# A change to a kernel

A Trainium2 kernel in Tile. Each change is traced through the code before it is run; then its result is given, and at the end why.

## The inputs

From the reference program:

~~~python
D_MODEL = 1024
BATCH = 1
SEQ = 256
DEPTH = 1
CHUNK = 64
Q_BLOCK = 128
SSD_INNER = D_MODEL // 2
SSD_HEAD_DIM = 64
SSD_HEADS = SSD_INNER // SSD_HEAD_DIM
SSD_GROUPS = 2
SSD_STATE = 128
SSD_CONV = 4
SSD_BC = SSD_GROUPS * SSD_STATE
XBC_DIM = SSD_INNER + 2 * SSD_BC
MLA_V = 64
MLA_HEADS = (D_MODEL - SSD_INNER) // MLA_V
MLA_NOPE = 64
MLA_ROPE = 32
Q_LORA = 384
KV_LORA = 256
ROPE_BASE = 10000.0
MIX_WIDTH = SSD_INNER + MLA_HEADS * MLA_V
OFF_Z = 0
OFF_XBC = OFF_Z + SSD_INNER
OFF_DT = OFF_XBC + XBC_DIM
OFF_QA = OFF_DT + SSD_HEADS
OFF_KVA = OFF_QA + Q_LORA
OFF_KR = OFF_KVA + KV_LORA
IN_COLS = OFF_KR + MLA_ROPE
N_EXPERTS = 32
TOP_K = 4
D_FF_EXPERT = 1024
SWIGLU_LIMIT = 7.0
SWIGLU_ALPHA = 1.702
MOE_BLOCK = 256
NORM_EPS = 1e-6
MAX_STREAM_OFFSET = 16384
kernel_name = 'hybrid_ssd_mla_moe_stream_block'
~~~

The reference program's inputs, by name, type and shape:

~~~text
x: float32 [1, 256, 1024]
c: float32 [1, 1024]
positions: int32 [1, 256]
w_ada: float32 [1, 1024, 6144]
b_ada: float32 [1, 6144]
pre_mix_norm: float32 [1, 1024]
w_in: float32 [1, 1024, 2216]
conv_w: float32 [1, 4, 1024]
conv_b: float32 [1, 1024]
dt_bias: float32 [1, 8]
a_log: float32 [1, 8]
d_skip: float32 [1, 8]
ssd_norm: float32 [1, 512]
q_a_norm: float32 [1, 384]
w_q_up: float32 [1, 384, 768]
kv_a_norm: float32 [1, 256]
w_kv_up: float32 [1, 256, 1024]
mla_norm: float32 [1, 512]
w_out: float32 [1, 1024, 1024]
post_mix_norm: float32 [1, 1024]
pre_ffn_norm: float32 [1, 1024]
w_router: float32 [1, 1024, 32]
b_router: float32 [1, 32]
w_gate_up: float32 [1, 32, 1024, 2048]
b_gate_up: float32 [1, 32, 2048]
w_down: float32 [1, 32, 1024, 1024]
b_down: float32 [1, 32, 1024]
post_ffn_norm: float32 [1, 1024]
~~~

## The kernel

This version passes the check below. Parts that the changes do not touch are left out, as marked.

~~~python
import math
from contextlib import ExitStack
import numpy as np
import concourse.bass as bass
import concourse.tile as tile
from concourse import mybir
F32 = mybir.dt.float32
F32R = mybir.dt.float32r
BF = mybir.dt.bfloat16
I32 = mybir.dt.int32
U32 = mybir.dt.uint32
AF = mybir.ActivationFunctionType
OP = mybir.AluOpType
AX = mybir.AxisListType
PSUM = bass.MemoryType.PSUM
D = 1024
S = 256
P = 128
TT = S // P
KT = D // P
CHUNK = 64
NE = 32
# ... lines 23 to 37 left out
def constants():
    c = np.zeros((P, IDW + CEND), np.float32)
    i = np.arange(P)
    same = (i[:, None] // CHUNK) == (i[None, :] // CHUNK)
# ... lines 42 to 49 left out
    for t in range(TT):
        c[:, CQ + 2 * t + t] = i < CHUNK
        c[:, CK + 2 * t + t] = np.where(i >= CHUNK, -BIG, 0.0)
    c[:, CE : CE + NE] = np.arange(NE)[None, :]
    return c.base
# ... lines 55 to 60 stand in the diff
    def __init__(self, alloc, tags):
        self.alloc, self.free, self.todo, self.held = alloc, list(tags), [], {}
        self.idle, self.pairs, self.want_small = {"x0"}, [], 0
    def want(self, name, load, pair=False):
        self.want_small += not pair
        self.todo.append((name, load, pair))
    def side(self, load):
        self.todo.append((None, load, None))
    def pump(self):
        while self.todo:
            name, load, pair = self.todo[0]
            if name is not None and not (self.pairs if pair else self.free):
# ... lines 73 to 77 left out
            if not pair:
                self.want_small -= 1
            tag = (self.pairs if pair else self.free).pop(0)
# ... lines 81 to 86 left out
    def join(self, *tags):
        self.idle.update(tags)
        for t in tags:
            i = HALF[t][0]
            if all(u in self.idle for u in PAIRS[i]):
                self.idle -= set(PAIRS[i])
                self.pairs.append(i)
    def take(self, name):
        return self.held[name][0]
    def done(self, name):
        self.add(self.held.pop(name)[1])
    def add(self, *tags):
        for t in tags:
            if isinstance(t, int):
                self.pairs.append(t)
            elif self.want_small and t[0] == "w":
                self.free.append(t)
# ... lines 104 to 106 left out
def body(ctx, tc, a, out, ne=NE):
    nc = tc.nc
    V, A, G, T, SP = nc.vector, nc.scalar, nc.gpsimd, nc.tensor, nc.sync
    sb = ctx.enter_context(tc.tile_pool(name="sb", bufs=1))
    whole = {}
    def tl(shape, name, tag=None, dt=F32):
        tag = tag or name
        if tag not in HALF:
            return sb.tile(shape, dt, tag=tag, name=name)
        i, j = HALF[tag]
        if i not in whole:
            whole[i] = pair(i, "".join(PAIRS[i]))
        return part_of(whole[i], j, shape)
    def pair(i, name, dt=F32):
        whole[i] = sb.tile([P, 4096], dt, tag=f"pair{i}", name=name)
        return whole[i]
# ... lines 123 to 128 left out
    def buffer(name, tag):
        return sb.tile([P, 4096], F32, tag=f"pair{tag}", name=name) if isinstance(tag, int) else tl([P, 2048], name, tag)
# ... lines 131 to 134 left out
    SP.dma_start(early[E_C : E_C + 8, :], a["c"].rearrange("b (k q) -> (b k) q", q=P))
    SP.dma_start(early[E_PM : E_PM + 8, :], a["pre_mix_norm"].rearrange("l (k q) -> (l k) q", q=P))
    SP.dma_start(early[E_B1 : E_B1 + 16, :], a["b_ada"][:, 0:2048].rearrange("l (k q) -> (l k) q", q=P))
# ... lines 138 to 140 left out
    x = tl([P, TT, D], "x")
    for t in range(TT):
        SP.dma_start(x[:, t, :], a["x"].rearrange("b (t p) d -> p (b t) d", p=P)[:, t, :])
# ... lines 144 to 147 left out
    v1, v2, v3 = (tl([P, 2048], f"v{i}", f"v{i}") for i in (1, 2, 3))
    badd = v1[:, 1536:2048]
    V.memset(badd, 0.0)
    brt = tl([P, NE], "brt")
    wr = v2[:, 1792:2048].rearrange("p (k e) -> p k e", k=KT)
    bgr = tl([P, 4, P], "bgr")
    g1b = tl([P, D], "g1b")
    small = []
    def side(dst, src):
        small.append((dst, src))
# ... lines 158 to 162 left out
    for r, src, n in ((0, a["b_ada"][:, 3072:5120], 8), (8, a["pre_ffn_norm"], 4)):
        side(prm2[r : r + n, :], src.rearrange("l (k q) -> (l k) q", q=2 * P))
    rows(R_QA, a["q_a_norm"], 3)
    rows(R_KA, a["kv_a_norm"], 2)
    rows(R_SN, a["ssd_norm"], 4)
# ... lines 168 to 174 stand in the diff
    side(bgr.rearrange("p r q -> p (r q)"), a["b_gate_up"].rearrange("l e (m q) -> (l e m) q", q=4 * P))
    side(g1b, a["post_mix_norm"].to_broadcast([P, D]))
    st_ = Stream(buffer, [f"w{j}" for j in range(RING)])
    w_ada = a["w_ada"].rearrange("l (k p) c -> p (l k) c", p=P)
    w_adh = a["w_ada"].rearrange("l (k p) (s h c) -> p (l k) s h c", p=P, h=2, c=512)
# ... lines 180 to 185 left out
    def ld(view, src):
        def f(t):
            SP.dma_start(view(t), src)
        return f
    def want_mod(h, ks):
        for k0 in ks:
            def f(t, k0=k0):
                tv = t.rearrange("p (k s c) -> p k s c", k=2, s=2)
                for s in range(2):
                    SP.dma_start(tv[:, :, s, :], w_adh[:, k0 : k0 + 2, s, h, :])
            st_.want(f"mod{h}{k0}", f)
    def halves(t):
        return t.rearrange("p (k c) -> p k c", k=2)
# ... lines 199 to 204 left out
    def ld_nat(k0):
        def f(t):
            tv = natv(t)
            SP.dma_start(tv[:, :, 0:392], w_in[:, k0 : k0 + 2, 1536:1928])
            SP.dma_start(tv[:, :, 392:424], w_in[:, k0 : k0 + 2, 2184:2216])
            SP.dma_start(tv[:, :, 424:680], w_in[:, k0 : k0 + 2, 1928:2184])
        return f
    def some(n):
        for _ in range(min(n, len(small))):
            dst, src = small.pop(0)
            def f(dst=dst, src=src):
                tc.keep_in_program_order(SP.dma_start(dst, src))
            st_.side(f)
    want_mod(0, (0, 2, 4, 6))
    for q in range(4):
        st_.want(f"xbc{2 * q}", ld(halves, w_in[:, 2 * q : 2 * q + 2, 512:1536]))
        if q < 2:
            want_mod(1, (4 * q,))
        st_.want(f"nat{2 * q}", ld_nat(2 * q))
        if q < 2:
            want_mod(1, (4 * q + 2,))
    some(8)
    for k0 in range(0, KT, 4):
        st_.want(f"z{k0}", ld(zv, w_in[:, k0 : k0 + 4, 0:512]))
# ... lines 229 to 231 left out
    st_.want("wq0", ld(qv, w_q[:, 0:2, :]))
    some(4)
    st_.want("wkv", ld(halves, w_kv))
    some(2)
    def want_wo(*ks):
        for k0 in ks:
# ... lines 238 to 246 stand in the diff
        SP.dma_start(t[:, 0:D], a["post_ffn_norm"].to_broadcast([P, D]))
        SP.dma_start(t[0:NE, D : 2 * D], a["b_down"].rearrange("l e d -> (l e) d"))
    def ld_last(ch):
        def f(t):
            def go(j, r0, n, c0, w):
                SP.dma_start(halfv(t)[:, 4 * j + r0 : 4 * j + r0 + n, c0 : c0 + w], w_dn[ne - 1][:, j, r0 : r0 + n, 512 * ch + c0 : 512 * ch + c0 + w])
            for c0, w in ((0, 256), (256, 256)) if ch else ((0, 512),):
                go(0, 0, 4, c0, w)
                if c0 == 0:
                    go(1, 0, 4, c0, w)
                else:
                    go(1, 0, 2, c0, w)
                    go(1, 2, 2, c0, w)
        return f
    def halfv(t):
        return t.rearrange("p (f c) -> p f c", f=FT)
# ... lines 263 to 268 stand in the diff
            st_.want(f"dn{e}_{j}", ld(lambda t: t, w_dn[e][:, j].rearrange("p r c -> p (r c)")) if e < ne - 1 else ld_last(j), True)
    st_.pump()
    ones = tl([P, P], "ones")
    V.memset(ones, 1.0)
    onesb = tl([P, P], "onesb", dt=BF)
    V.memset(onesb, 1.0)
    epsc = tl([P, 1], "epsc")
    V.memset(epsc, EPS)
    epsw = tl([P, 1], "epsw")
    halfpi = tl([P, 1], "halfpi")
# ... lines 279 to 284 stand in the diff
    cnt = tl([1, NE], "cnt", dt=I32)
    md2 = tl([P, 2, KT], "md2")
    def d_of(q):
        return slice(256 * (q // 2) + q % 2, 256 * (q // 2) + 256, 2)
# ... lines 289 to 292 left out
        A.activation(m, ss, AF.Sqrt, bias=epsc, scale=1.0 / width)
# ... lines 294 to 297 left out
    with ExitStack() as fc:
        ps = fc.enter_context(tc.tile_pool(name="ps", bufs=1, space=PSUM))
        turn = {}
        def bank(name, tag="A"):
            return ps.tile([P, 512], F32, tag=tag, name=name, bufs={"A": 4, "B": 2, "Z": 2}[tag])
# ... lines 303 to 306 left out
        def evac(dst, src, eng=None):
# ... lines 308 to 312 left out
            else:
                A.copy(dst, src)
        def transpose_rows(src, nk, evac_fn, tag, first=0):
            for k0 in range(first, nk, 2):
                b = bank("tr", tag)
                bv = b.rearrange("p (k t q) -> p k t q", k=2, t=TT)
                n = min(2, nk - k0)
                for k in range(n):
                    for t in range(TT):
                        T.transpose(bv[:, k, t, :], src[:, t, (k0 + k) * P : (k0 + k + 1) * P], ident)
                evac_fn(k0, n, b)
        pt = bank("pt", "B")
        T.transpose(pt[:, :E_END], early, ident[:E_END, :E_END])
        prE = tl([P, E_END], "prE")
# ... lines 327 to 333 stand in the diff
        ang = tl([P, TT, 16], "ang")
        for t in range(TT):
            V.tensor_scalar(ang[:, t, :], freq, pos[:, t : t + 1], None, op0=OP.mult)
        MAGIC = 1.5 * 2.0**23
        kk = tl([P, TT, 16], "kk")
        V.tensor_scalar(kk, ang, 1.0 / (2 * math.pi), MAGIC, op0=OP.mult, op1=OP.add)
        V.tensor_scalar(kk, kk, MAGIC, None, op0=OP.subtract)
        rest = 2 * math.pi
        for j, bits in enumerate((7, 9, 11, 24)):
# ... lines 343 to 349 left out
        V.tensor_scalar(ang, ang, 0.5, None, op0=OP.mult)
# ... lines 351 to 354 left out
        A.activation(ch_, ang, AF.Sin, bias=halfpi, scale=-1.0)
        cos = tl([P, TT, 16], "cos")
        sin = tl([P, TT, 16], "sin")
        V.scalar_tensor_tensor(sin, sh_, 2.0, ch_, op0=OP.mult, op1=OP.mult)
        V.scalar_tensor_tensor(cos, sh_, -2.0, sh_, op0=OP.mult, op1=OP.mult)
        V.tensor_scalar(cos, cos, 1.0, None, op0=OP.add)
        ssx = tl([P, TT], "ssx")
        xn = tl([P, TT, D], "xn", "f0")
        for t in range(TT):
            A.activation(xn[:, t, :], x[:, t, :], AF.Square, accum_out=ssx[:, t : t + 1])
        rx = rstd_of(ssx, TT, D, "rx")
        for t in range(TT):
            A.activation(xn[:, t, :], x[:, t, :], AF.Copy, scale=rx[:, t : t + 1])
        hT = tl([P, KT, S], "hT", "f1")
        hThl = pair(4, "hThl", F32R)
        hTh, hTl = (part_of(hThl, j, [P, KT, S]) for j in range(2))
        transpose_rows(xn, KT, lambda k0, n, b: evac(hT[:, k0 : k0 + n, :].rearrange("p k s -> p (k s)"), b[:, : n * S], "a"), "A")
        def split(w, i, n=2048, eng=V, parts=1, heng=A, own=None):
            t = pair(i, "whl", F32R)
            hi = t[:, :n] if own is None else tl([P, 2048], "whi", own, F32R)[:, :n]
            lo = t[:, 2048 : 2048 + n]
            for i in range(parts):
                sl = slice(i * n // parts, (i + 1) * n // parts)
                if heng is A:
                    A.copy(hi[:, sl], w[:, sl])
                else:
                    tc.keep_in_program_order(heng.tensor_copy(hi[:, sl], w[:, sl]))
                eng.tensor_tensor(lo[:, sl], w[:, sl], hi[:, sl], op=OP.subtract)
            return hi, lo
# ... lines 384 to 387 left out
        a1 = tl([P, KT], "a1")
        sel = tl([P, 2], "sel")
        V.memset(sel, 0.0)
        for g in range(4):
# ... lines 392 to 398 stand in the diff
            for k0 in range(0, KT, 2):
                w = st_.take(f"mod{h}{k0}").rearrange("p (k s c) -> p k s c", k=2, s=2)
                for k in range(2):
                    for s in range(2):
                        o = 64 * k + 32 * s
                        T.matmul(b[o : o + 32, :], crep[:, k0 + k, :], w[:, k, s, :], start=k0 == 0, stop=k0 == KT - 2)
# ... lines 405 to 411 stand in the diff
            half = two([P, 2, 4], "mh")
            ksl = slice(4 * h, 4 * h + 4)
            V.tensor_tensor(half, mc[:, 8 * h : 8 * h + 8].rearrange("p (k s) -> p s k", s=2),
                            prE[:, E_B1 : E_B1 + 16].rearrange("p (s k) -> p s k", s=2)[:, :, ksl], op=OP.add)
# ... lines 416 to 430 stand in the diff
                for ct in range(8):
                    mm3(pa[ct // 2][:, ct % 2, :], [v[:, k, ct * P : (ct + 1) * P] for v in w], (hTh[:, k0 + k, :], hTl[:, k0 + k, :]),
                        k0 + k == 0 and ct % 2 == 0, k0 + k == KT - 1, skip_group_check=True)
        def split_nat(q):
            w = [natv(v) for v in split(st_.take(f"nat{2 * q}"), 7, 1360, eng=G)]
            st_.done(f"nat{2 * q}")
            return w
        def in_nat(q, w):
            k0 = 2 * q
            for k in (0, 1):
                for t in range(TT):
                    h = [v[:, k0 + k, t * P : (t + 1) * P] for v in (hTh, hTl)]
# ... lines 443 to 460 stand in the diff
            in_nat(q, wn)
        pt = pn[1][:, 424 : 424 + R_ALL]
        T.transpose(pt[:, :R_END], prm[:R_END, :], ident[:R_END, :R_END])
        for r in range(2):
# ... lines 465 to 468 left out
        qk = pair(7, "qk")
        qkn = part_of(qk, 0, [P, TT, QL + KVL])
        for t in range(TT):
            V.tensor_copy(qkn[:, t, :QL], pn[t][:, 8 : 8 + QL])
            A.copy(qkn[:, t, QL:], pn[2][:, t * 256 : t * 256 + 256])
# ... lines 474 to 480 left out
        ordered = tc.manual_schedule(engines={mybir.EngineType.PE})
# ... lines 482 to 490 left out
        def gate_in(k0):
            zc = zv(st_.take(f"z{k0 - k0 % 4}"))[:, k0 % 4 : k0 % 4 + 2, :]
            if k0 % 4 == 0:
                zts[0] = pair(5 + k0 // 4, "zt", F32R)
            zt = part_of(zts[0], k0 // 2 % 2, [P, 2, 2, 512])
            A.copy(zt[:, 0], zc)
            G.tensor_tensor(zt[:, 1], zc, zt[:, 0], op=OP.subtract)
            if k0 % 4 == 2:
                st_.done(f"z{k0 - 2}")
            for k in range(2):
                for t in range(TT):
                    mm3(pz[t], [v[:, k0 + k, t * P : (t + 1) * P] for v in (hTh, hTl)], [zt[:, j, k, :] for j in range(2)], k0 + k == 0, k0 + k == KT - 1)
            if k0 == KT - 2:
# ... lines 504 to 506 left out
        def rope(dst, src, t, n, cos, sin):
# ... lines 508 to 510 left out
            for m, (o, by) in enumerate(((0, cb), (16, sb_), (16, cb), (0, sb_))):
                V.tensor_tensor(ts_[m], src[:, :, o : o + 16], by, op=OP.mult)
            V.tensor_tensor(dst[:, :, 0:16], ts_[0], ts_[1], op=OP.subtract)
# ... lines 514 to 516 left out
        def q_up(t, h):
            wq0 = st_.take("wq0")
# ... lines 519 to 522 left out
            bv = b[:, :384].rearrange("p (h c) -> p h c", h=4)
            hsl = slice(4 * h, 4 * h + 4)
            A.activation(qn[:, t, hsl, 0:96], bv, AF.Copy, scale=rq[:, t : t + 1])
            rope(qn[:, t, hsl, 64:96], qn[:, t, hsl, 64:96], t, 4, cos, sin)
            if t + h == 2:
                st_.done("wq0")
        def kv_up(t, h):
            wkv = halves(st_.take("wkv"))
# ... lines 531 to 533 left out
            bv = b.rearrange("p (h c) -> p h c", h=4)
            A.activation(kn[:, t, 4 * h : 4 * h + 4, 0:64], bv[:, :, 0:64], AF.Copy, scale=rkv[:, t : t + 1])
            A.activation(vn[:, t, h * 256 : h * 256 + 256].rearrange("p (h c) -> p h c", h=4), bv[:, :, 64:128], AF.Copy, scale=rkv[:, t : t + 1])
            if t + h == 2:
                st_.done("wkv")
# ... lines 539 to 545 stand in the diff
            for h in range(2):
                sl = slice(1024 * h, 1024 * h + 1024)
                if k == 0:
                    tc.keep_in_program_order(V.tensor_scalar(w[:, sl], w[:, sl], crep[:, k, 0:1], None, op0=OP.mult))
                else:
                    tc.keep_in_program_order(V.scalar_tensor_tensor(part_sum[0][:, sl], w[:, sl], crep[:, k, 0:1], part_sum[0][:, sl], op0=OP.mult, op1=OP.add))
            if k == 0:
                part_sum[0] = w
            else:
                st_.done(f"ada1{k}")
        def ada(n=1):
            for _ in range(min(n, len(rows_left))):
# ... lines 558 to 574 stand in the diff
        xc = tl([P, 8, S], "xc", "f1")
        def conv(ct):
            xb = pa[ct // 2][:, ct % 2, :]
            A.activation(xc[:, ct, :], xb, AF.Identity, bias=col(R_CB + ct), scale=col(R_CW + 24 + ct))
            for j in range(3):
                s = 3 - j
                V.scalar_tensor_tensor(xc[:, ct, s:], xb[:, : S - s], col(R_CW + 8 * j + ct), xc[:, ct, s:], op0=OP.mult, op1=OP.add)
# ... lines 582 to 597 left out
        qkx = pair(6, "qkx")
# ... lines 599 to 609 left out
        G.tensor_scalar(e2, ev, 2.0, None, op0=OP.add)
        V.reciprocal(e2, e2)
        G.tensor_scalar(av, av, -1.0, None, op0=OP.mult)
        G.tensor_scalar(dtv, dtv, 0.0, None, op0=OP.max)
        G.tensor_tensor(ev, ev, e2, op=OP.mult)
        G.tensor_tensor(e2, ev, ev, op=OP.mult)
        pl = tl([P, TT, NH], "pl")
        G.tensor_scalar(pl, e2, 2.0 / 17, 2.0 / 15, op0=OP.mult, op1=OP.add)
        for j in (13, 11, 9, 7, 5, 3, 1):
            G.tensor_tensor(pl, pl, e2, op=OP.mult)
            G.tensor_scalar(pl, pl, 2.0 / j, None, op0=OP.add)
        G.tensor_tensor(pl, pl, ev, op=OP.mult)
        G.tensor_tensor(dtv, dtv, pl, op=OP.add)
        da = tl([P, TT, NH], "da")
        G.tensor_tensor(da, dtv, av[:, None, :].to_broadcast([P, TT, NH]), op=OP.mult)
# ... lines 625 to 645 left out
        qkt = pair(7, "qkt")
        qT, kT = (part_of(qkt, j, [P, NH, S]) for j in range(2))
        def qk_tr(h0):
            for src, dst in ((qn, qT), (kn, kT)):
                b = bank("qkt")
                bv = b.rearrange("p (h t q) -> p h t q", h=2, t=TT)
                for h in range(2):
                    for t in range(TT):
                        T.transpose(bv[:AUG, h, t, :], src[:, t, h0 + h, :], ident)
                evac(dst[:AUG, h0 : h0 + 2, :].rearrange("p h s -> p (h s)"), b[:AUG, :])
        onxs = pair(6, "onxs")
        onx = onxs[:, 0:2048]
        on = onx[:, 0:1024].rearrange("p (t c) -> p t c", t=TT)
# ... lines 659 to 661 left out
        at, prs = [], {}
        def score(i):
# ... lines 664 to 666 left out
            bv = b.rearrange("p (h k) -> p h k", h=per)
            for h in range(per):
                T.matmul(bv[:, h, :], qT[:AUG, h0 + h, t * P : (t + 1) * P], kT[:AUG, h0 + h, 0:kl], start=True, stop=True)
            mx = two([P, 4], "mx")
            V.tensor_reduce(mx[:, :per], bv, axis=AX.X, op=OP.max)
            V.tensor_scalar(mx[:, :per], mx[:, :per], -SCALE, None, op0=OP.mult)
            pr = two([P, 512], "pr")
            for h in range(per):
                A.activation(pr[:, h * kl : (h + 1) * kl], bv[:, h, :], AF.Exp, bias=mx[:, h : h + 1], scale=SCALE,
# ... lines 676 to 704 left out
        def sums_of_da():
            b = bank("cs", "B")
            for m, by in enumerate((ublk, cst[:, CB : CB + P])):
                T.matmul(b[:, 16 * m : 16 * m + 16], by, da.rearrange("p t h -> p (t h)"), start=True, stop=True)
# ... lines 709 to 712 left out
            V.tensor_tensor(dte, csa[:, 16:32].rearrange("p (t h) -> p t h", t=TT), cs, op=OP.subtract)
# ... lines 714 to 724 left out
        y = v2[:, 0:1024].rearrange("p (t c) -> p t c", t=TT)
        def xc_tr(ct):
            b = bank("xt", "B")
            bv = b.rearrange("p (t c q) -> p t c q", t=TT, c=2)
            for c in range(2):
                for t in range(TT):
                    T.transpose(bv[:, t, c, :], xc[:, ct + c, t * P : (t + 1) * P], ident)
            bf = b.rearrange("p (t c) -> p t c", t=TT)
            evac(xs[:, :, ct * P : ct * P + 256] if ct < 4 else bn, bf)
            if ct == 2:
                for t in range(TT):
                    V.tensor_tensor(xdt[:, t], heads(xs[:, t, :]), hb(dtv[:, t, :]), op=OP.mult)
                    G.tensor_tensor(xw[:, t], xdt[:, t], hb(dte[:, t, :]), op=OP.mult)
                for t in range(TT):
                    G.tensor_tensor(heads(y[:, t, :]), heads(xs[:, t, :]), hb(hd[:, 2, :]), op=OP.mult)
        cbs = tl([P, TT, 2, P], "cbs")
        def cb():
            b = bank("cb", "B")
            for t in range(TT):
                for g in range(2):
                    ts_ = slice(t * P, (t + 1) * P)
                    T.matmul(b[:, (2 * t + g) * P : (2 * t + g + 1) * P], xc[:, 4 + g, ts_], xc[:, 6 + g, ts_], start=True, stop=True)
            evac(cbs.rearrange("p t g l -> p (t g l)"), b)
        st = []
        def state(c):
# ... lines 750 to 755 left out
            bv = heads(b)
            if c == 0:
                A.copy(pv, bv)
            else:
                V.tensor_tensor(pv, st[-1], hb(dec[:, c - 1, :]), op=OP.mult)
                V.tensor_tensor(pv, pv, bv, op=OP.add)
            st.append(pv)
        def y_off(t):
# ... lines 764 to 775 left out
            G.tensor_tensor(yv[o:], yv[o:], tmp[o:], op=OP.add)
        mds = {}
        def decay(t, h0):
            md = (two([P, 512], "md") if t == 0 else onx[:, 1024 + 128 * h0 : 1536 + 128 * h0]).rearrange("p (h l) -> p h l", h=4)
            b = bank("rr", "B")
            bv = b.rearrange("p (h l) -> p h l", h=4)
            for h in range(4):
                T.matmul(bv[:, h, :], da[:, t, h0 + h : h0 + h + 1].to_broadcast([P, P]), ublk, start=True, stop=True)
            for h in range(4):
                V.scalar_tensor_tensor(md[:, h, :], bv[:, h, :], cs[:, t, h0 + h : h0 + h + 1], cst[:, CM : CM + P],
                                       op0=OP.subtract, op1=OP.add)
            A.activation(md, md, AF.Exp)
            V.tensor_tensor(md, md, cbs[:, t, h0 // 4, None, :].to_broadcast([P, 4, P]), op=OP.mult)
# ... lines 789 to 798 left out
        mix = pair(7, "mix", F32R)
        mixl, mixh = (part_of(mix, j, [P, KT, S]) for j in range(2))
        def ev_mix(off, r):
            def f(k0, n, b):
                for k in range(n):
                    h, bk = mixh[:, off + k0 + k, :], b[:, k * S : (k + 1) * S]
                    A.activation(h, bk, AF.Copy, scale=col(r + k0 + k))
                    V.scalar_tensor_tensor(mixl[:, off + k0 + k, :], bk, col(r + k0 + k), h, op0=OP.mult, op1=OP.subtract)
            return f
        wo, pm = {}, []
        def part(k, i, own=None):
            wo[k] = [halves(v) for v in split(st_.take(f"wo{k}"), i, parts=4, eng=G, heng=G if k >= 4 else A, own=own)]
            st_.done(f"wo{k}")
# ... lines 812 to 815 left out
        tiles = [(t, h) for t in range(TT) for h in range(2)]
        def spread(dst, r, j):
            for h in range(2):
                b = bank("bc", "Z")
                T.matmul(b, ones[32 * (j + h) : 32 * (j + h) + 1, :], ms[r][32 * (j + h) : 32 * (j + h) + 1, :], start=True, stop=True)
                V.tensor_tensor(dst[:, h * 512 : h * 512 + 512], b, dst[:, h * 512 : h * 512 + 512], op=OP.mult)
        s2, a2 = md2[:, 0, :], md2[:, 1, :]
        wra = tl([P, KT, NE], "wra")
        def columns():
            b2 = prT[:, R_B2 : R_B2 + 16].rearrange("p (r h q) -> p r h q", r=2, h=2)
            for r in range(2):
# ... lines 827 to 834 stand in the diff
            sw = tl([P, KT, NE], "sw", "prm")
            V.tensor_tensor(sw, wr, s2[:, :, None].to_broadcast([P, KT, NE]), op=OP.mult)
            sr = tl([P, NE], "sr", "ro1_0")
            V.tensor_reduce(sr, sw.rearrange("p k e -> p e k"), axis=AX.X, op=OP.add)
            b = bank("br", "Z")
            T.matmul(b[:, :NE], ones, sr, start=True, stop=True)
            V.tensor_tensor(brt, b[:, :NE], brt, op=OP.add)
# ... lines 842 to 847 left out
        def half_logits(src, h, tag, eng):
# ... lines 849 to 853 left out
            def use(dst):
                for q in range(4):
                    T.matmul(dst[:, :NE], xq[:, q * P : (q + 1) * P], wra[:, 4 * h + q, :], start=h + q == 0, stop=h * q == 3)
# ... lines 857 to 878 left out
        ada()
        score(1)
        ada()
        ada()
        ada()
# ... lines 884 to 899 left out
        ada()
# ... lines 901 to 908 left out
        ada()
        score(5)
        flip[0] = 0
        turn_p(4)
        values(3)
        part(6, 5)
        decay(0, 4)
        values(4)
# ... lines 917 to 923 stand in the diff
        ro = rstd_of(sso, TT, 512, "ro")
        V.tensor_scalar(on[:, 0, :], on[:, 0, :], ro[:, 0 : 1], None, op0=OP.mult)
        ada()
        V.tensor_scalar(on[:, 1, :], on[:, 1, :], ro[:, 1 : 2], None, op0=OP.mult)
        ada()
        y_diag(0)
        transpose_rows(on, 4, ev_mix(4, R_MN), "A")
        pm += [bank(f"pm{j}") for j in range(4)]
        y_diag(1)
        proj(*tiles[1], (4, 5))
        flip[0] = 0
# ... lines 935 to 947 stand in the diff
                V.tensor_scalar(y[:, t, g * 256 : g * 256 + 256], y[:, t, g * 256 : g * 256 + 256], ry[:, 2 * t + g : 2 * t + g + 1], None, op0=OP.mult)
        spread(g1b, 0, 0)
        proj(*tiles[3], (6, 7))
        columns()
        proj(*tiles[0], (6, 7))
# ... lines 953 to 955 left out
        st_.add(5)
# ... lines 957 to 960 left out
        lg = tl([P, TT, NE], "lg")
# ... lines 962 to 964 left out
        eq = tl([P, TT, NE, 4], "eq", "pt0")
        mskb = tl([P, TT, NE], "mskb", dt=BF)
        def rstd2(ss, r):
            V.tensor_scalar(ss[:, 0:1], ss[:, 0:1], 1.0 / D, EPS, op0=OP.mult, op1=OP.add)
            A.activation(r, ss[:, 1:2], AF.Sqrt, bias=ss[:, 0:1], scale=1.0 / D)
            V.reciprocal(r, r)
        def mixed(t, h):
            sl = slice(h * 512, h * 512 + 512)
            A.activation(scr, pm[2 * t + h], AF.Square, accum_out=ssm[:, t, h : h + 1])
            V.tensor_tensor(pgs[t][:, sl], pm[2 * t + h], g1b[:, sl], op=OP.mult)
        def residual(t):
            rm = tl([P, 1], f"rm{t}")
            rstd2(ssm[:, t, :], rm)
            for h in range(2):
                sl = slice(h * 512, h * 512 + 512)
                V.scalar_tensor_tensor(x[:, t, sl], pgs[t][:, sl], rm, x[:, t, sl], op0=OP.mult, op1=OP.add)
                A.activation(scr, x[:, t, sl], AF.Square, accum_out=ss2[:, t, h : h + 1])
            rstd2(ss2[:, t, :], r2[:, t : t + 1])
        def logits(t):
            V.scalar_tensor_tensor(lg[:, t, :], pl[t][:, :NE], r2[:, t : t + 1], brt, op0=OP.mult, op1=OP.add)
        def chosen(t):
# ... lines 986 to 988 left out
            V.tensor_tensor(eq[:, t], cst[:, CE : CE + NE, None].to_broadcast([P, NE, 4]), ixf[:, t, None, :].to_broadcast([P, NE, 4]), op=OP.is_equal)
            with nc.allow_low_precision(reason="zeros and ones"):
                V.tensor_reduce(mskb[:, t, :], eq[:, t], axis=AX.X, op=OP.add)
        def rank(t):
            b = bank(f"rk{t}")
            if t:
                T.matmul(b[:, :NE], onesb, mskb[:, 0, :], start=True, stop=False)
            T.matmul(b[:, :NE], ltb, mskb[:, t, :], start=t == 0, stop=True)
            V.scalar_tensor_tensor(rkp[:, t, :], b[:, :NE], 1.0, mskb[:, t, :], op0=OP.add, op1=OP.mult)
# ... lines 998 to 1003 left out
        st_.add(4, 6, 7)
        pl = [bank(f"pl{t}") for t in range(TT)]
        use = [half_logits(x[:, 0, :], h, f"md{h}", "av"[h]) for h in range(2)]
# ... lines 1007 to 1011 left out
        use = [half_logits(x[:, 1, :], h, f"pr{h}", "va"[h]) for h in range(2)]
# ... lines 1013 to 1015 left out
        st_.add(8)
# ... lines 1017 to 1020 left out
        pc_ = bank("ct")
        for t in range(TT):
            T.matmul(pc_[0:1, 0:NE], onesb[:, 0:1], mskb[:, t, :], start=t == 0, stop=t == TT - 1)
        tc.keep_in_program_order(V.tensor_copy(cnt, pc_[0:1, 0:NE]))
    mp = ctx.enter_context(tc.tile_pool(name="mp", bufs=1, space=PSUM))
    acc = tl([P, TT, D], "acc", "f1")
    iota = cst[:, CIO : CIO + CAP]
    def gather(e):
# ... lines 1029 to 1031 left out
        pg = mp.tile([P, 512], F32, tag="sm", name="pg")
# ... lines 1033 to 1036 left out
        A.copy(xg, pg)
        return xg
    def gathered(e, xg):
        pg = mp.tile([P, 4, 2, CAP], F32, tag="sm", name="pgt")
        for q in range(4):
            T.transpose(pg[:, q].rearrange("p h s -> p (h s)"), xg[:, d_of(q)], ident)
        xT = tl([P, KT, CAP], "xT", f"pr{e % 2}")
        V.tensor_tensor(xT.rearrange("p (h q) s -> p q h s", h=2), pg, a2.rearrange("p (h q) -> p q h", h=2)[:, :, :, None].to_broadcast([P, 4, 2, CAP]), op=OP.mult)
        V.tensor_tensor(xT, xT, s2[:, :, None].to_broadcast([P, KT, CAP]), op=OP.add)
        return xT
    def halves_of_up():
        return [mp.tile([P, 512], F32, tag="gu", name="gu", bufs=2) for _ in range(2)]
    def up(gu, xT, ws, ks):
        for k in ks:
            for h in range(2):
                for g in range(2):
                    T.matmul(gu[h][64 * g : 64 * g + 64, :], xT[:, k, :], ws(k)[:, g * 1024 + h * 512 : g * 1024 + h * 512 + 512],
                             start=k == 0, stop=k == KT - 1)
    def up_out(gu, tag, copy=V.tensor_copy):
        gs = [tl([P, 512], f"gs{h}", (tag, "md0")[h]) for h in range(2)]
        A.copy(gs[0], gu[0])
        copy(gs[1], gu[1])
        return gs
    def rows_of(c):
        return slice(c, 512, 4)
    def act(e, gs, parts=1):
        tp = [mp.tile([P, 4, 2, CAP], F32, tag="tp", name="tp", bufs=2) for _ in range(2)]
# ... lines 1064 to 1066 left out
        bv = biasT[:, e * 16 : e * 16 + 16].rearrange("p (g f) -> p f g", g=2)
# ... lines 1068 to 1070 left out
        def biased(i):
            fs = slice(i * n, i * n + n)
            for h in range(i * n // 4, (i + 1) * n // 4):
                hs = slice(4 * h, 4 * h + 4)
                V.tensor_tensor(u[:, hs], tp[h], bv[:, hs, :, None].to_broadcast([P, 4, 2, CAP]), op=OP.add)
        biased(0)
        for i in range(parts):
            fs = slice(i * n, i * n + n)
# ... lines 1079 to 1087 left out
    def down(e, ac, wd, swap):
        py = mp.tile([P, 512], F32, tag="py", name="py")
# ... lines 1090 to 1095 left out
    def keep_down(e, py):
# ... lines 1097 to 1099 left out
        A.copy(comb[e & 1][0:64, :], py[0:64, :])
        V.tensor_copy(comb[(e & 1) ^ 1][64:128, :], py[64:128, :])
    def spread_cols(es):
        go = tl([P, TT, 4, CAP], "go", "pt0")
        for t in range(TT):
            for j, ee in enumerate(es):
                V.tensor_scalar(go[:, t, j, :], iota, rkp[:, t, ee : ee + 1], gate[:, t, ee : ee + 1], op0=OP.is_equal, op1=OP.mult)
        return go
    def spread_mats(go, tag="bgr"):
        pg = mp.tile([P, 2, TT, P], F32, tag="sm", name="pgt")
# ... lines 1110 to 1113 left out
        A.copy(gt, pg)
        return gt
    bias_left = [(t, ch) for t in range(TT) for ch in range(2)]
    def scatter(lhs, rhs, bias=None, tag="pc", chs=(0, 1), ts=range(TT)):
        for t in ts:
            for ch in chs:
                pc = mp.tile([P, 512], F32, tag=tag, name="pc", bufs=2)
                if bias is not None and (t, ch) == bias_left[0]:
                    T.matmul(pc, bias[:, t, :], end[0:NE, D + ch * 512 : D + ch * 512 + 512], start=True, stop=False)
                T.matmul(pc, lhs(t, ch), rhs(ch), start=bias is None or (t, ch) != bias_left[0], stop=True)
                V.tensor_tensor(acc[:, t, ch * 512 : ch * 512 + 512], acc[:, t, ch * 512 : ch * 512 + 512], pc, op=OP.add)
    def warm(n):
        b = mp.tile([P, 512], F32, tag="tp", name="warm", bufs=2)
# ... lines 1127 to 1129 left out
    def ov_up(e, rk, wg, tag):
# ... lines 1131 to 1137 left out
        pg = mp.tile([P, 256], F32, tag="sm", name="pgo")
# ... lines 1139 to 1142 left out
        A.copy(xg, pg)
        G.memset(go, 0.0)
        for t in range(TT):
            for j in (0, 2, 4):
                V.tensor_scalar(go[:, t, j, :], io, rk[:, t : t + 1], gate[:, t, e : e + 1], op0=OP.is_equal, op1=OP.mult)
        warm(5)
        pg = mp.tile([P, 2, 4, OV], F32, tag="sm", name="pgp")
        for c in range(2):
            T.transpose(pg[:, c].rearrange("p j s -> p (j s)"), xg[:, c::2], ident)
        xT = tl([P, KT, OV], "xTo", "pv0")
        V.tensor_tensor(xT.rearrange("p (j c) s -> p c j s", c=2), pg, a2.rearrange("p (j c) -> p c j", c=2)[:, :, :, None].to_broadcast([P, 2, 4, OV]), op=OP.mult)
        V.tensor_tensor(xT, xT, s2[:, :, None].to_broadcast([P, KT, OV]), op=OP.add)
        pg = mp.tile([P, TT, 2, P], F32, tag="sm", name="pgq")
# ... lines 1156 to 1158 left out
        A.copy(ovt, pg)
        gu = mp.tile([P, 512], F32, tag="py", name="guo")
        for k in range(KT):
            for j in range(4):
                T.matmul(gu[OV * j : OV * j + OV, :], xT[:, k, :], wg(k)[:, j * 512 : j * 512 + 512], start=k == 0, stop=k == KT - 1)
        gs = tl([P, 512], "gso", "md1")
        A.copy(gs, gu)
        warm(2)
        tp = mp.tile([P, 4, 2, 2, OV], F32, tag="sm", name="tpo")
# ... lines 1168 to 1171 left out
        for g in range(2):
            bv = biasT[:, e * 16 + 8 * g : e * 16 + 8 * g + 8].rearrange("p (h c) -> p c h", h=2)
            V.tensor_tensor(u[:, :, g], tp[:, :, g], bv[:, :, :, None].to_broadcast([P, 4, 2, OV]), op=OP.add)
        V.tensor_scalar(u, u, 7.0, None, op0=OP.min)
# ... lines 1176 to 1180 left out
    def ov_down(wd, ovt):
        py = mp.tile([P, 512], F32, tag="py", name="pyo")
# ... lines 1183 to 1189 left out
        A.copy(yo, py)
        scatter(lambda t, ch: ovt[:, t, ch, :], lambda ch: yo)
    def overflow(e, wg, wd, tag):
        n = nc.values_load(cnt[0:1, e : e + 1], min_val=0, max_val=S)
        with tc.If(n > CAP, label=f"more{e}"):
            rk = tl([P, TT], "rk")
            first = CAP + OV * (e % 2)
            def blocks():
                V.tensor_scalar(rk, rkp[:, :, e], float(first), None, op0=OP.subtract)
                with tc.For_i(0, (n - first + OV - 1) // OV, 1):
                    ov_down(wd, ov_up(e, rk, wg, tag))
                    V.tensor_scalar(rk, rk, float(OV), None, op0=OP.subtract)
            if first == CAP:
                blocks()
            else:
                with tc.If(n > first):
                    blocks()
                V.tensor_scalar(rk, rkp[:, :, e], float(CAP), None, op0=OP.subtract)
                ov_down(wd, ov_up(e, rk, wg, tag))
    def gates_by_expert():
        pg = mp.tile([P, TT, P], F32, tag="sm", name="pgb")
        for t in range(TT):
            T.transpose(pg[:NE, t, :], gate[:, t, :], ident)
# ... lines 1213 to 1223 stand in the diff
    gs = wd = gt = None
    xT = gathered(0, gather(0))
    e4 = tl([P, TT, 4], "e4")
    tc.keep_in_program_order(V.tensor_tensor(e4, m8[:, :, 0:4], m8[:, :, 0:1].to_broadcast([P, TT, 4]), op=OP.subtract))
    A.activation(e4, e4, AF.Exp)
    d4 = tl([P, TT], "d4")
    V.tensor_reduce(d4, e4, axis=AX.X, op=OP.add)
    V.reciprocal(d4, d4)
    V.tensor_tensor(e4, e4, d4[:, :, None].to_broadcast([P, TT, 4]), op=OP.mult)
    for t in range(TT):
        V.tensor_tensor(eq[:, t], eq[:, t], e4[:, t, None, :].to_broadcast([P, NE, 4]), op=OP.mult)
    V.tensor_reduce(gate, eq, axis=AX.X, op=OP.add)
    def weights_down(e):
        ts_ = [st_.take(f"dn{e}_{j}") for j in range(2)]
        if e < ne - 1:
            return lambda f, ch: ts_[f // 4][:, f % 4 * D + ch * 512 : f % 4 * D + ch * 512 + 512]
        return lambda f, ch: halfv(ts_[ch])[:, f, :]
    def weights_up(e):
        ts_ = [st_.take(f"gu{e}_{j}") for j in range(KT // 2)]
        return lambda k: ts_[k // 2][:, k % 2 * 2 * FF : k % 2 * 2 * FF + 2 * FF]
    def finish_down(e, ac, wd):
        keep_down(e, down(e, ac, wd, e & 1))
        for j in range(2):
            st_.done(f"dn{e}_{j}")
# ... lines 1248 to 1253 stand in the diff
        if e == last - 1:
            finish_down(e - 1, ac, wdp)
        if e == last:
            py = down(e - 1, ac, wdp, 0)
            ylp = tl([P, 512], "yl", "pv2")
            A.copy(ylp, py)
        gu = halves_of_up()
        tc.mark_branch_hint_location(f"more{e}", engines=[mybir.EngineType.PE])
        up(gu, xT, wg, range(0, 2))
        if ahead:
            overflow(e, wg, wd, f"pr{(e + ahead) % 2}")
            st_.done(f"gu{e}_0")
# ... lines 1266 to 1278 left out
        gs = up_out(gu, "g1b", A.copy if e == last else V.tensor_copy)
        if not ahead:
            overflow(e, wg, wd, f"pr{(e + ahead) % 2}")
        for j in range(1 if ahead else 0, KT // 2):
            st_.done(f"gu{e}_{j}")
        if e == 9:
            end = late[0]
            bias = gates_by_expert()
        pair = e > 0 and e % 2 == 0
        if pair and e < last - 1:
# ... lines 1289 to 1293 left out
        if pair and e == last - 1:
# ... lines 1295 to 1299 left out
        if e == last - 2:
            xTl = gathered(last, gather(last))
            gtl = spread_mats(spread_cols((last - 1, last - 1, last, last)), "cbs")
# ... lines 1303 to 1309 left out
    def last_scatter(t, i, now=True):
# ... lines 1311 to 1317 left out
        if i == 0:
            V.tensor_scalar(ssf[:, t, 0:1], ssf[:, t, 0:1], 1.0 / D, EPS, op0=OP.mult, op1=OP.add)
        elif i == 1:
            V.scalar_tensor_tensor(ssf[:, t, 1:2], ssf[:, t, 1:2], 1.0 / D, ssf[:, t, 0:1], op0=OP.mult, op1=OP.add)
        else:
            A.activation(ssf[:, t, 2:3], ssf[:, t, 2:3], AF.Sqrt, bias=ssf[:, t, 1:2], scale=1.0 / D)
# ... lines 1324 to 1326 left out
    for i, tag in ((0, "gu"), (1, "pc"), (2, "tp")):
        c0, w = parts[i]
        ch = c0 // 512
        for t in range(TT):
            fin[t, i] = mp.tile([P, 512], F32, tag=tag, name="fin", bufs=2)
# ... lines 1332 to 1336 left out
    ordered = tc.manual_schedule(engines={mybir.EngineType.PE, mybir.EngineType.Activation, mybir.EngineType.DVE})
    ordered.__enter__()
    yl = []
    for i, (c0, w) in enumerate(parts):
        py = mp.tile([P, 512], F32, tag=("py", "sm", "py")[i], name="pyl")
# ... lines 1342 to 1346 left out
        yl.append(tl([P, w], f"yl{i}", ("bn", "pt0", "md1")[i]))
        A.copy(yl[i], py[:, 0:w])
# ... lines 1349 to 1351 left out
    def normed(t, h):
        sl = slice(h * 512, h * 512 + 512)
        rf = ssf[:, t, 2:3]
        if (t, h) == (1, 0):
            A.activation(acc[:, t, sl], acc[:, t, sl], AF.Copy, scale=rf)
            G.tensor_tensor(x[:, t, sl], x[:, t, sl], acc[:, t, sl], op=OP.add)
        else:
            V.scalar_tensor_tensor(x[:, t, sl], acc[:, t, sl], rf, x[:, t, sl], op0=OP.mult, op1=OP.add)
# ... lines 1360 to 1368 left out
    for t, h in ((0, 0), (0, 1), (1, 1), (1, 0)):
        sl = slice(h * 512, h * 512 + 512)
        SP.dma_start(out[0, t * P : (t + 1) * P, sl], x[:, t, sl])
    ordered.__exit__(None, None, None)
_INS = ["x", "c", "positions", "w_ada", "b_ada", "pre_mix_norm", "w_in", "conv_w", "conv_b", "dt_bias", "a_log", "d_skip",
        "ssd_norm", "q_a_norm", "w_q_up", "kv_a_norm", "w_kv_up", "mla_norm", "w_out", "post_mix_norm", "pre_ffn_norm",
        "w_router", "b_router", "w_gate_up", "b_gate_up", "w_down", "b_down", "post_ffn_norm"]
def kernel(**inputs):
# ... lines 1377 to 1382 left out
    out = nc.dram_tensor("out_0", (1, S, D), F32, kind="ExternalOutput").ap()
# ... lines 1384 to 1387 left out
~~~

## The check

Each version is built for the chip and then run in the instruction-level simulator with its race detector on. The run must end, and the outputs must be finite and agree with the reference within bounds. A version can fail by a data race, a semaphore race, a deadlock, NaN or inf, wrong values, a read of memory that it has not written, or a refusal by the build. The simulator fills memory that was never written with NaN and refuses most reads of bytes that still belong to an earlier tile. Tile gives a tile its slot at its first write; tiles of one tag take their slots in the order in which the code first writes them, while other ready work may be reordered; a deadlock over slots is found when the kernel is built.

## Change 1, to the kernel above

~~~diff
--- before.py
+++ after.py
@@ -55,6 +55,7 @@
 R_CW, R_CB, R_QA, R_KA, R_SN, R_MN, R_END, R_B2, R_PF, R_ALL = 0, 32, 40, 43, 45, 49, 53, 53, 69, 77
 E_C, E_PM, E_B1, E_END = 0, 8, 16, 32
 RING = 7
+GATED = 14
 PAIRS = (("w0", "w1"), ("w2", "w3"), ("w4", "w5"), ("w6", "x0"), ("f2", "f3"), ("f4", "f5"), ("f0", "f6"), ("f7", "f8"), ("v1", "v3"))
 HALF = {t: (i, j) for i, p in enumerate(PAIRS) for j, t in enumerate(p)}
 class Stream:
@@ -168,7 +169,7 @@
     rows(R_MN, a["mla_norm"], 4)
     for j, n in enumerate(("dt_bias", "a_log", "d_skip")):
         side(hd[:, j, :], a[n].to_broadcast([P, NH]))
-    for j, o in enumerate((2048, 2560, 5120, 5632)):
+    for j, o in enumerate((2048, 2560)):
         side(badd[32 * j : 32 * j + 1, :], a["b_ada"][:, o : o + 512])
     side(brt, a["b_router"].to_broadcast([P, NE]))
     side(wr.rearrange("p (j r) e -> p j (r e)", r=2), a["w_router"].rearrange("l (j p r) e -> p (l j) (r e)", p=P, r=2))
@@ -238,9 +239,9 @@
             st_.want(f"wo{k0}", ld(halves, w_out[:, k0 : k0 + 2, :]))
     for r in (1, 2):
         want_wo(*{2: (4, 6)}.get(r, ()))
-        for k in range(KT):
-            st_.want(f"ada{r}{k}", ld(lambda t: t, w_ada[:, k, 2048 * r : 2048 * r + 2048]))
-            some(1)
+        for k in range(0, KT, r):
+            st_.want(f"ada{r}{k}", ld(lambda t: t, w_ada[:, k, 2048:4096]) if r == 1 else ld(halves, w_ada[:, k : k + 2, 4096:5120]))
+            some(r)
     want_wo(0, 2)
     late = []
     def ld_end(t):
@@ -263,6 +264,9 @@
     for e in range(ne):
         if e == 8:
             st_.side(lambda: late.append(tl([P, 2 * D], "end", "v2")) or ld_end(late[0]))
+        if e == GATED:
+            for k in (0, 4):
+                st_.want(f"gate{k}", ld(lambda t: t.rearrange("p (k c) -> p k c", k=4), w_ada[:, k : k + 4, 5120:6144]), True)
         for j in range(KT // 2):
             st_.want(f"gu{e}_{j}", ld(lambda t: t, w_gu[e][:, j]), True)
         for j in range(2):
@@ -279,6 +283,7 @@
     V.memset(halfpi, math.pi / 2)
     scr = tl([P, 512], "scr", dt=BF)
     prT = tl([P, P], "prT")
+    crep = tl([P, KT, 32], "crep")
     biasT = tl([P, 4 * P], "biasT")
     gate = tl([P, TT, NE], "gate")
     rkp = tl([P, TT, NE], "rkp")
@@ -327,7 +332,6 @@
         V.tensor_copy(prE, pt[:, :E_END])
         cact = tl([P, KT], "cact")
         A.activation(cact, prE[:, E_C : E_C + KT], AF.Silu)
-        crep = v2[:, 1536:1792].rearrange("p (k e) -> p k e", k=KT)
         V.tensor_copy(crep, cact[:, :, None].to_broadcast([P, KT, 32]))
         pos = tl([P, TT], "pos")
         V.tensor_copy(pos, posi)
@@ -392,7 +396,6 @@
             V.memset(sel[32 * g : 32 * g + 1, g % 2 : g % 2 + 1], 1.0)
         pn = [bank("pn0", "B")]
         mc = pn[0][:, 440:456]
-        last_mod = [None]
         sums = {}
         def mod_sum(h):
             b = bank("mo", "Z")
@@ -405,7 +408,7 @@
                 st_.done(f"mod{h}{k0}")
             sums[h] = two([P, 512], "md")
             A.copy(sums[h], b)
-        def mod_use(h):
+        def mod_use(h, between=()):
             for j in range(4):
                 T.matmul(mc[:, 8 * h + 2 * j : 8 * h + 2 * j + 2], sums[h][:, j * P : (j + 1) * P], sel, start=h + j == 0, stop=True,
                          skip_group_check=True)
@@ -416,15 +419,36 @@
             V.scalar_tensor_tensor(a1[:, ksl], half[:, 1, :], 1.0, prE[:, E_PM + 4 * h : E_PM + 4 * h + 4], op0=OP.add, op1=OP.mult)
             for j in range(4):
                 k = 4 * h + j
+                if between and j == 0:
+                    between[0](0)
                 A.activation(hTh[:, k, :], hT[:, k, :], AF.Identity, bias=half[:, 0, j : j + 1], scale=a1[:, k : k + 1])
+                if between and j == 1:
+                    between[0](1)
                 tm = v2[:, 1024 + S * (j % 2) : 1024 + S * (j % 2) + S]
                 V.tensor_scalar(tm, hT[:, k, :], a1[:, k : k + 1], half[:, 0, j : j + 1], op0=OP.mult, op1=OP.add)
-                last_mod[0] = V.tensor_tensor(hTl[:, k, :], tm, hTh[:, k, :], op=OP.subtract)
+                V.tensor_tensor(hTl[:, k, :], tm, hTh[:, k, :], op=OP.subtract)
+                if between and j < 2:
+                    between[1](j)
         pa = []
         def split_xbc(q):
             w = [halves(v) for v in split(st_.take(f"xbc{2 * q}"), 5 + q % 2, parts=2)]
             st_.done(f"xbc{2 * q}")
             return w
+        def split_first():
+            w = st_.take("xbc0")
+            t = pair(5, "whl", F32R)
+            def hi(j):
+                A.copy(t[:, 1024 * j : 1024 * j + 1024], w[:, 1024 * j : 1024 * j + 1024])
+            def lo(j):
+                sl = slice(1024 * j, 1024 * j + 1024)
+                V.tensor_tensor(t[:, 2048:][:, sl], w[:, sl], t[:, sl], op=OP.subtract)
+            return [halves(t[:, :2048]), halves(t[:, 2048:])], (hi, lo)
+        def in_first(w):
+            for k in (0, 1):
+                for i, j in ((0, 0), (0, 1), (1, 0)):
+                    for ct in range(8):
+                        T.matmul(pa[ct // 2][:, ct % 2, :], w[i][:, k, ct * P : (ct + 1) * P], (hTh, hTl)[j][:, k, :],
+                                 start=i + j + k == 0 and ct % 2 == 0, stop=False, skip_group_check=True)
         def in_xbc(q, w):
             k0 = 2 * q
             for k in (0, 1):
@@ -443,18 +467,21 @@
                     mm3(pn[t][:, :424], h, [v[:, k, 0:424] for v in w], k0 + k == 0 and t == 1, k0 + k == KT - 1, skip_group_check=True)
                     mm3(pn[2][:, t * 256 : t * 256 + 256], h, [v[:, k, 424:680] for v in w], k0 + k + t == 0, k0 + k == KT - 1,
                         skip_group_check=True)
-        mod_sum(0)
-        mod_use(0)
+        with tc.manual_schedule(engines={mybir.EngineType.Activation, mybir.EngineType.DVE}):
+            mod_sum(0)
+            wx, between = split_first()
+            mod_use(0, between)
+        st_.done("xbc0")
         pa += [bank(f"pa{j}").rearrange("p (c s) -> p c s", c=2) for j in range(4)]
         pn += [bank("pn1", "B"), bank("pn2", "Z")]
         for q in range(4):
-            if q == 0:
-                with tc.issue_after(last_mod[0].ins):
-                    wx = split_xbc(q)
-            else:
+            if q:
                 wx = split_xbc(q)
             wn = split_nat(q)
-            in_xbc(q, wx)
+            if q:
+                in_xbc(q, wx)
+            else:
+                in_first(wx)
             if q == 1:
                 mod_sum(1)
                 mod_use(1)
@@ -539,7 +566,7 @@
         mm = {}
         ms = []
         WEIGHED = 5
-        rows_left = [(1, k) for k in range(WEIGHED, KT)] + [(1, 0)] + [(2, k) for k in range(KT)]
+        rows_left = [(1, k) for k in range(WEIGHED, KT)] + [(1, 0)] + [(2, k) for k in range(0, KT, 2)]
         part_sum = {}
         def weighed(k):
             w = st_.take(f"ada1{k}")
@@ -558,17 +585,18 @@
                 r, k = rows_left.pop(0)
                 if (r, k) == (1, WEIGHED) or r == 2 and k == 0:
                     mm[r] = bank(f"mm{r}", "Z")
-                done = (r, k) in ((1, 0), (2, KT - 1))
+                done = (r, k) in ((1, 0), (2, KT - 2))
                 w = st_.take(f"ada{r}{k}")
-                by = ones[:, 0:32] if (r, k) == (1, 0) else crep[:, k, :]
                 for j in range(4):
+                    by = ones[:, 0:32] if (r, k) == (1, 0) else crep[:, k + (r - 1) * (j // 2), :]
                     T.matmul(mm[r][32 * j : 32 * j + 32, :], by, w[:, 512 * j : 512 * j + 512], start=k == (WEIGHED if r == 1 else 0), stop=done)
                 st_.done(f"ada{r}{k}")
                 if done:
                     ms.append(v2[:, 1024:1536] if r == 1 else tl([P, 512], "ms1", "cbs"))
-                    own, oth = (slice(0, 64), slice(64, 128)) if r == 1 else (slice(64, 128), slice(0, 64))
-                    V.tensor_tensor(ms[r - 1][own, :], mm[r][own, :], badd[own, :], op=OP.add)
-                    A.copy(ms[r - 1][oth, :], mm[r][oth, :])
+                    own = slice(0, 64 if r == 1 else 0)
+                    if r == 1:
+                        V.tensor_tensor(ms[0][own, :], mm[r][own, :], badd[own, :], op=OP.add)
+                    A.copy(ms[r - 1][own.stop :, :], mm[r][own.stop :, :])
         def shared_key(t):
             rope(krr[:, t], dtk[:, t, None, 8:40], t, 1, cos, sin)
             V.tensor_copy(kn[:, t, :, 64:96], krr[:, t].to_broadcast([P, NH, 32]))
@@ -827,8 +855,11 @@
                 b = bank("mt2", "Z")
                 for q in range(4):
                     T.transpose(b[:, q * P : (q + 1) * P], ms[r][:, d_of(q)], ident)
-                bv = b.rearrange("p (q j m) -> p j q m", q=4, j=4)[:, 2 - 2 * r : 4 - 2 * r, :, 0]
-                V.tensor_tensor(md2[:, r, :].rearrange("p (h q) -> p h q", h=2), bv, b2[:, r], op=OP.add)
+                bv = b.rearrange("p (q j m) -> p j q m", q=4, j=4)[:, :, :, 0]
+                mv = md2[:, r, :].rearrange("p (h q) -> p h q", h=2)
+                V.tensor_tensor(mv, bv[:, 2:4], b2[:, r], op=OP.add)
+                if r:
+                    V.tensor_tensor(mv, mv, bv[:, 0:2], op=OP.add)
             V.scalar_tensor_tensor(a2, a2, 1.0, prT[:, R_PF : R_PF + KT], op0=OP.add, op1=OP.mult)
             V.tensor_tensor(wra, wr, a2[:, :, None].to_broadcast([P, KT, NE]), op=OP.mult)
         def shift_logits():
@@ -917,7 +948,6 @@
         decay(1, 0)
         flip[0] = 1
         turn_p(5)
-        ada()
         decay(1, 4)
         values(5)
         y_off(1)
@@ -935,13 +965,10 @@
         bias_columns()
         proj(*tiles[0], (4, 5))
         part(0, 6, "f1")
-        ada()
         ry = rstd_of(ssy.rearrange("p t g -> p (t g)"), 4, 256, "ry")
         proj(*tiles[3], (4, 5))
         proj(*tiles[2], (4, 5))
         part(2, 4)
-        ada()
-        ada()
         proj(*tiles[1], (6, 7))
         for t in range(TT):
             for g in range(2):
@@ -1213,11 +1240,29 @@
         gT = tl([NE, TT, P], "gT", "prm")
         A.copy(gT, pg[:NE])
         return gT
+    gm = []
+    def last_gate():
+        b = mp.tile([P, 512], F32, tag="pc", name="mg", bufs=2)
+        for k in range(KT):
+            w = st_.take(f"gate{k - k % 4}")
+            for h in range(2):
+                o = 64 * (k % 2) + 32 * h
+                T.matmul(b[o : o + 32, :], crep[:, k, :], w[:, k % 4 * D + h * 512 : k % 4 * D + h * 512 + 512], start=k < 2, stop=k >= KT - 2)
+        for k in (0, 4):
+            st_.done(f"gate{k}")
+        gm.append(tl([P, 512], "gm", "cbs"))
+        A.copy(gm[0], b)
+        gm.append(tl([P, 2, P], "gsel"))
+        G.memset(gm[1], 0.0)
+        for h in range(2):
+            A.dma_start(gm[0][32 * h + 1 : 32 * h + 2, :], a["b_ada"][:, 5120 + 512 * h : 5632 + 512 * h])
+            for o, n in ((32 * h, 2), (64 + 32 * h, 1)):
+                G.memset(gm[1][o : o + n, h, :], 1.0)
     def gain():
         for h in range(2):
             sl = slice(h * 512, h * 512 + 512)
             b = mp.tile([P, 512], F32, tag="pc", name="bc", bufs=2)
-            T.matmul(b, ones[64 + 32 * h : 65 + 32 * h, :], ms[1][64 + 32 * h : 65 + 32 * h, :], start=True, stop=True)
+            T.matmul(b, gm[1][:, h, :], gm[0], start=True, stop=True)
             V.tensor_tensor(end[:, sl], b, end[:, sl], op=OP.mult)
         return end[:, 0:D]
     G.memset(acc, 0.0)
@@ -1248,6 +1293,8 @@
     bias = None
     last = ne - 1
     for e in range(ne):
+        if e == GATED:
+            last_gate()
         wg = weights_up(e)
         wdp, wd = wd, weights_down(e)
         ahead = e in (0, 2, 3, last)
~~~

### Trace

1. Hunks in order.
- `GATED = 14`.
- `badd` loads: partitions 0 and 32 only.
- `ada2k`: four loads of 2 x 1024 columns (4096:5120); `some(r)` still totals 16.
- New pair loads `gate0`, `gate4`, ahead of `gu14_*`.
- `crep` leaves `v2` for its own tile.
- `last_mod` removed; `mod_use` gains `between`; `split_first` (pair 5) and `in_first` (banks `pa`) added; a manual schedule on ACT and DVE.
- `rows_left`, `ada`: four r=2 trips; `ms[1]` evacuated by ACT alone.
- `columns`: two partial sums added for r=1.
- Three `ada()` calls removed.
- `last_gate`: bank "pc", tile `gm` in tag "cbs", tile `gsel`, two ACT DMAs, GpSimd memsets; `gain` uses them.

2. Count of `ada()` calls. `rows_left` goes from 3+1+8 = 12 entries to 3+1+4 = 8. The hunks remove one call near line 920 and three near 938-944, which is four, not the three listed in step 1. Printed calls left: 878, 880, 881, 882, 900, 909, and two around the `on` scaling, which makes 8. All rows are consumed before `columns()` reads `ms[1]`.

3. The r=2 matmuls. `halves` lays the tile out as [k, k+1] x 1024 columns, so block j is row k + j//2, column half j%2. `by = crep[:, k + (r - 1) * (j // 2), :]` gives the matching row: k=0 uses 0,0,1,1 and k=6 uses 6,6,7,7. Each j owns one quadrant; start at k=0, stop at k = KT-2 = 6. For r=1 the factor is zero and the index stays k.

4. Evacuation. For r=2, `own = slice(0, 0)`, so `A.copy(ms[1][0:, :], mm[2][0:, :])` covers all 128 partitions. For r=1 the add reads `badd[0:64]`, whose rows 0 and 32 are still loaded over the memset zeros. The `small` list shrinks by two, and `some` takes `min(n, len(small))`.

5. `columns`. For r=0, `bv[:, 2:4]` equals the old slice `2 - 0 : 4 - 0`. For r=1 the old slice 0:2 held both halves of 4096:5120; these are now quadrants (0,1) for even k and (2,3) for odd k. Adding `bv[:, 2:4]`, `b2` and `bv[:, 0:2]` gives the full sum. Each `tensor_tensor` has one PSUM input.

6. `split_first` and `in_first`. `hi(0)` is traced at j=0 before the activation and `lo(0)` at the end of j=0; `hi(1)` at j=1, `lo(1)` after it. Each `lo` follows its `hi`, and `st_.done("xbc0")` follows both. In `in_first`, start is set on (0,0), k=0, even ct; the odd ct matmul then finds cleared bits in its own columns and overwrites, and later products accumulate. The Trainium skill, "PSUM — Partial Sum Buffer", names this idiom as sound for disjoint columns. The body of `mm3` is left out.

7. Can the manual block deadlock? ACT's `hi(0)` waits on the `xbc0` load, wanted directly after the four `mod0*` loads, so it has one of the 7 ring slots at the first pump. Pair 5 has no earlier printed tenant. DVE's `lo(j)` waits on that same load and on ACT work placed earlier in the order, so no cycle forms.

8. Gate loads. A pair buffer is [P, 4096]; `k=4` gives 4 x 1024, matching `w_ada[:, k : k + 4, 5120:6144]`. Are both held at `take`? They precede `gu14_0..3` and `dn14_0..1` in `todo`. `weights_up(14)` and `weights_down(14)` need those six loaded right after `last_gate`. With nine pairs and `dn13_0/1` still held, seven are available: gate0, gate4, four gu, dn14_0. The two `done` calls free two pairs for dn14_1; the pump at the end of `add` is left out.

9. `last_gate` matmuls. `o` = 64(k%2)+32h gives quadrants 0,1 for even k and 2,3 for odd k; start at k=0,1, stop at k=6,7. All 128 partitions are written before `A.copy(gm[0], b)`. The DMA overwrites rows 1 and 33 with 512 bias values after the copy, a write-after-write that Tile tracks on the tile. `gsel[:, 0]` selects rows 0, 1, 64 and `gsel[:, 1]` rows 32, 33, 96: even sum, bias, odd sum. The memsets start at partitions 0, 32, 64, 96 on SBUF. `crep` now survives the reuse of `v2` by `end` at e=8.

10. Tag "cbs" has one slot (`bufs=1`; it is not in `HALF`). Tenants in write order: `cbs`, `ms1`, now `gm` at e=14, then `gtl` from `spread_mats(..., "cbs")` at `e == last - 2` = 29. `ms1` no longer has `gain` as a reader, so its last reader is `columns()` and `gm` gets the slot cleanly.

11. Does `gm` release before `gtl` is written? `gm[0]` is read in `gain()`, which stands where `ms[1]` was read. In the passing version `ms1` held the same tag until `gain()`, and `gtl` took the slot at e=29. That version built without a slot deadlock, which bounds the `gain()` call from above: its matmuls do not depend on anything behind `gtl`. The call itself is left out.

12. The lower bound. `gain()` multiplies `end`, bound at `e == 9`, and indexes `gm[1]`, which exists from e=14. A call between e=9 and e=13 would hit an empty list at build. `gain()` returns `end[:, 0:D]` for use on the final sums, and the call site is left out. The printed lines show no call before e=14.

13. Neighbours. `last_gate` sits outside every `tc.If`, at the top of trip 14. Bank "pc" (bufs=2) is released by the ACT copy; `scatter` tiles on that tag are read at once by DVE. In `gain`, the matmul reads `gsel` after overlapping GpSimd memsets. The Trainium skill, "GPSIMD Engine Reference", warns that consecutive Pool instructions are no barrier across cores, but each core serves the same partitions in both memsets.

14. Space. `crep` adds 8 x 32 x 4 = 1024 bytes and `gsel` 2 x 128 x 4 = 1024 bytes per partition. Nine pairs take 147,456 bytes, `x` and `v2` 16,384 more; many smaller tiles are left out, so the total cannot be formed.

15. Weighing. Indices, accumulation flags and the counts of steps 2 to 9 agree, and no printed line leads to a certain fault. Possible faults, by the order met: a build refusal for 2 KiB more SBUF or for the unseen position of `gain()`, then a slot cycle on "cbs" or the pairs. The riskiest new access is the DMA into `gm[0]` rows 1 and 33, ordered behind `A.copy(gm[0], b)` on the same tile and ahead of the matmul in `gain`. The version is expected to pass.

Verdict before the run: it passes the check (chance of passing: 66 in 100).

### Result

The version passed the check. It also gave the right result on a Trainium2 chip.

## Why change 1 passed

A near version failed with a data race:

~~~text
PsumBankConflict: PSUM bank conflict (core 0): PE WRITE(bc_8982) and the earlier PE WRITE(bc_8982) both use PSUM bank 7, partitions 0-31, and nothing orders them: the earlier instruction is PE instruction #2258 and engine PE is only synchronized with PE instructions through #2229. PSUM collision: two Tensor Engine matmuls from different row tiles (stationary operands at SBUF partitions 32 and 0, tiling mode 32x128) write the same PSUM bank quadrant (partitions 0-127 and 0-127) without ordering. The PE array runs different row tiles of one tiling mode concurrently; on trn2 this is NRT error 1004 (PSUM_COLLISION) at 4 or more fp32 columns per matmul and silently wrong sums at 1-2 columns.
[cut]
~~~

From that version to this one:

~~~diff
--- before.py
+++ after.py
@@ -248,5 +248,4 @@
         SP.dma_start(t[:, 0:D], a["post_ffn_norm"].to_broadcast([P, D]))
         SP.dma_start(t[0:NE, D : 2 * D], a["b_down"].rearrange("l e d -> (l e) d"))
-        SP.dma_start(t[NE : NE + 1, D : 2 * D], a["b_ada"][:, 5120:6144])
     def ld_last(ch):
         def f(t):
@@ -1254,11 +1253,15 @@
         gm.append(tl([P, 512], "gm", "cbs"))
         A.copy(gm[0], b)
+        gm.append(tl([P, 2, P], "gsel"))
+        G.memset(gm[1], 0.0)
+        for h in range(2):
+            A.dma_start(gm[0][32 * h + 1 : 32 * h + 2, :], a["b_ada"][:, 5120 + 512 * h : 5632 + 512 * h])
+            for o, n in ((32 * h, 2), (64 + 32 * h, 1)):
+                G.memset(gm[1][o : o + n, h, :], 1.0)
     def gain():
         for h in range(2):
             sl = slice(h * 512, h * 512 + 512)
             b = mp.tile([P, 512], F32, tag="pc", name="bc", bufs=2)
-            T.matmul(b, ones[NE : NE + 1, :], end[NE : NE + 1, D + h * 512 : D + h * 512 + 512], start=True, stop=False)
-            for o in (32 * h, 64 + 32 * h):
-                T.matmul(b, ones[o : o + 1, :], gm[0][o : o + 1, :], start=False, stop=o >= 64)
+            T.matmul(b, gm[1][:, h, :], gm[0], start=True, stop=True)
             V.tensor_tensor(end[:, sl], b, end[:, sl], op=OP.mult)
         return end[:, 0:D]
~~~

The exposed place is `gain`, which adds three rows of `gm[0]` into one "pc" bank: the even-k sum, the bias and the odd-k sum.

The near version used three one-row matmuls on one tile `b`. For h = 0 their stationary operands were `ones[NE : NE + 1, :]` at partition 32, then `ones[o : o + 1, :]` at 0 and 64. The message names partitions 32 and 0 and two writes of `bc_8982`, which fits the first two. The rule is in the message and in the Trainium skill, "PSUM — Partial Sum Buffer": different row tiles must not write one bank at once, and software must order them. The `start` and `stop` flags do not. At 512 columns the message puts this at error 1004 on trn2 (not run there).

The passing version issues one matmul per tile, `T.matmul(b, gm[1][:, h, :], gm[0], start=True, stop=True)`, over all 128 rows. `gsel` picks rows 0, 1, 64 or 32, 33, 96, and `A.dma_start` puts the bias in rows 1 and 33. The zero-weighted rows are finite, since `A.copy(gm[0], b)` fills all 128 partitions. The one-row matmuls in `spread` and in the original `gain` were safe because each has its own PSUM tile.

The trace in hindsight. Step 9 carried the forecast, but no step tested row tiles in `gain`; step 15 named the DMA into `gm[0]` as riskiest.

Step 1, "Three `ada()` calls removed": four, as step 2 corrected. Step 2's first four line numbers are one too low (879, 881, 882 and 883); its count of 8 holds.

Step 13, "each core serves the same partitions in both memsets": false. Cores count from the operand's start partition. The zero fill writes partitions 32, 64 and 96 with cores 2, 4 and 6; the memsets starting there use core 0. The hazard is real on trn2; Tile's dependency on `gsel` likely orders them.

Steps 6, 8, 11 and 12 rested on left-out lines. The pass settles the space total, the position of `gain()` and the slot cycles.

To carry over. When a change sums rows from different SBUF partitions into one PSUM tile, list the start partition of each matmul's stationary operand. Short-K matmuls from different 32-row tiles of one tiling mode that write the same bank quadrant conflict when nothing orders them; a wait or an explicit drain between them, their own banks, or one full-height matmul with a selector each cure it.
